# A change to a kernel

A Trainium2 kernel in raw Bass. Each change is traced through the code before it is run; then its result is given, and at the end why.

## The inputs

From the reference program:

~~~python
D_MODEL = 1024
BATCH = 1
SEQ = 256
DEPTH = 2
DEC_BATCH = 8
DEC_SEQ = 1
PAST_LEN = 2048
PAGE_SIZE = 128
N_EVEN = (DEPTH + 1) // 2
N_ODD = DEPTH // 2
ALPHA = (2 * DEPTH) ** 0.25
BETA = (8 * DEPTH) ** -0.25
LN_EPS = 1e-5
MIX_WIDTH = D_MODEL
A_HEADS = 4
A_DK = 128
A_DV = 128
A_WIDTH = A_HEADS * A_DV
A_CHUNK = 64
B_WIDTH = MIX_WIDTH - A_WIDTH
POOL_SIZES = (2, 4, 8, 16)
B_GROUPS = len(POOL_SIZES)
B_GW = B_WIDTH // B_GROUPS
POOL_CTX = max(POOL_SIZES) - 1
IN_A_WIDTH = 2 * A_HEADS * A_DK + 2 * A_WIDTH + B_WIDTH
C_HEADS = 16
C_KV_HEADS = 2
C_GROUP = C_HEADS // C_KV_HEADS
C_HD = 64
WINDOW = 128
C_SCALE = C_HD ** -0.5
IN_C_WIDTH = (C_HEADS + 2 * C_KV_HEADS) * C_HD
N_MEM = 256
M_HEADS = 4
M_HD = D_MODEL // M_HEADS
M_SCALE = M_HD ** -0.5
PEER_HEADS = 8
N_KEYS = 128
N_EXPERTS = N_KEYS * N_KEYS
PEER_DQ = 256
PEER_TOPK = 16
PEER_BLOCK = 128
kernel_name = 'hybrid_hgrn2_pool_swa_peer_step'
F32 = jnp.float32
~~~

The reference program's inputs, by name, type and shape:

~~~text
x_prompt: float32 [1, 256, 1024]
x_sample: float32 [8, 1, 1024]
mem_prompt: float32 [1, 256, 1024]
state_hgrn: float32 [1, 8, 4, 128, 128]
state_pool: float32 [1, 8, 15, 512]
cache_swa_k: float32 [1, 8, 128, 2, 64]
cache_swa_v: float32 [1, 8, 128, 2, 64]
cache_mem_k: float32 [2, 8, 256, 4, 256]
cache_mem_v: float32 [2, 8, 256, 4, 256]
w_in_a: float32 [1, 1024, 2560]
hgrn_gamma: float32 [2, 512]
hgrn_norm_g: float32 [1, 512]
pool_w: float32 [1, 4, 128, 128]
pool_scale: float32 [1, 512]
w_out_a: float32 [1, 1024, 1024]
w_in_c: float32 [1, 1024, 1280]
attn_sinks: float32 [1, 16]
w_out_c: float32 [1, 1024, 1024]
mem_wq: float32 [2, 1024, 1024]
mem_wkv: float32 [2, 1024, 2048]
mem_wo: float32 [2, 1024, 1024]
peer_wq: float32 [2, 1024, 2048]
peer_subkeys: float32 [2, 8, 2, 128, 128]
peer_u: float32 [2, 16384, 1024]
peer_v: float32 [2, 16384, 1024]
ln_g: float32 [2, 3, 1024]
ln_b: float32 [2, 3, 1024]
~~~

## The kernel

This version passes the check below. Parts that the changes do not touch are left out, as marked.

~~~python
from contextlib import ExitStack
import concourse.bass as bass
from concourse import mybir
F32 = mybir.dt.float32
F32R = mybir.dt.float32r
F16 = mybir.dt.float16
U32 = mybir.dt.uint32
ALU = mybir.AluOpType
ACT = mybir.ActivationFunctionType
AX = mybir.AxisListType.X
P = 128
D = 1024
DC = D // P
TP = 256
TS = 8
T = TP + TS
# ... lines 17 to 26 left out
KV = 2
HEADS_C = 16
HD = 64
MH = 4
MHD = 256
NMEM = 256
# ... lines 33 to 37 left out
HC = DC // 2
KEYS_LATER = 3
# ... lines 40 to 44 left out
def hybrid_step(nc, io):
    with ExitStack() as top:
        step = Step(nc, io, top)
        with ExitStack() as body:
            for layer in range(LAYERS):
# ... lines 50 to 57 stand in the diff
                    step.open_caches(layer, attn)
                    query = attention_to_peer_query(step, layer, block)
                peer(step, layer, block, query)
        step.store_result()
class Step:
    def __init__(self, nc, io, top):
        self.nc, self.io = nc, io
# ... lines 65 to 70 left out
        self.mixed, operand_lo = self.pair("mixed_T", [P, DC, T], "operand_lo", [P, DC, T])
        self.operand = (operand_hi, operand_lo)
        self.later = None
        self.squares, self.slab_hi = self.pair("squares", [P, DC, T], "slab_hi", [P, 2, DC, P])
        self.ps = top.enter_context(nc.psum_tensor("banks", [P, 8, 512], F32))
        self.slab_ready = [nc.alloc_semaphore(f"slab_ready{s}") for s in range(SLOTS)]
        self.product_done = nc.alloc_semaphore("projection_product_done")
        self.slab_hi_ready = nc.alloc_semaphore("projection_slab_hi_ready")
# ... lines 79 to 85 stand in the diff
        self.stored = nc.alloc_semaphore("outputs_stored")
        self.constants_ready = nc.alloc_semaphore("constants_ready")
# ... lines 88 to 91 left out
        self.stores = 0
# ... lines 93 to 96 left out
        for layer in range(LAYERS):
# ... lines 98 to 122 left out
    def sem(self, name):
        s = self.nc.alloc_semaphore(name)
        self.layer_sems.append(s)
        return s
    def link(self, engine, name, instruction, wait=True):
        sem = {"vector": self.vector_done, "scalar": self.scalar_done, "gpsimd": self.gpsimd_done}[name]
# ... lines 129 to 132 left out
    def store(self, engine, dst, src):
        self.stores += 1
        engine.dma_start(dst, src).then_inc(self.stored, 16)
# ... lines 136 to 160 left out
        self.mem_v = self.sb(f"mem_v{layer}", [P, NMEM // P, D], ctx=ctx)
# ... lines 162 to 172 left out
    def store_result(self):
        nc, io = self.nc, self.io
        with nc.Block("result", no_gpsimd_drain=True) as block:
            @block.sync
            def _(sp):
                sp.wait_ge(self.stored, 16 * self.stores)
# ... lines 179 to 181 left out
def split_high(step, act, n):
    nc, k = step.nc, step.split_number[n]
    step.wait_slab(act, n)
    for g in range(2):
        if n - 2 in step.split_number:
            if g == 0:
                act.wait_ge(step.half_product_done, step.split_number[n - 2] + 1)
            else:
                act.wait_ge(step.product_done, step.product_count(n - 2))
        cs = slice(g * HC, (g + 1) * HC)
        nc.scalar.activation(step.slab_hi[:, (k + 1) % 2, cs], step.slab(n)[:, cs], ACT.Copy).then_inc(step.slab_hi_ready, 1)
def split_low(step, engine, n, halves):
    nc, k = step.nc, step.split_number[n]
    for g in halves:
        cs = slice(g * HC, (g + 1) * HC)
        engine.wait_ge(step.slab_hi_ready, 2 * k + g + 1)
        (nc.gpsimd if engine is nc.gpsimd else nc.vector).tensor_tensor(
            step.ring_lo[:, n % SLOTS, cs], step.slab(n)[:, cs], step.slab_hi[:, (k + 1) % 2, cs].bitcast(F32),
            ALU.subtract).then_inc(step.slab_lo_ready[g], 1)
def slabs_split(step, pool, n, halves=(0,)):
    for g in halves:
        pool.wait_ge(step.slab_lo_ready[g], step.split_number[n] + 1)
def product(step, pe, n, bank, s_part=None, operand=None, width=T, between=None, s_from=0, s_ahead=None):
    nc, k = step.nc, step.split_number[n]
    xh, xl = operand or step.operand
    wh, wl = step.slab_hi[:, (k + 1) % 2], step.ring_lo[:, n % SLOTS]
    out = step.ps[:, bank, 0:width]
    for c in range(DC):
        if c % HC == 0:
            pe.wait_ge(step.slab_lo_ready[c // HC], k + 1)
# ... lines 212 to 218 stand in the diff
        if c == HC - 1:
            last.then_inc(step.half_product_done, 1)
        if between is not None and c == between[0]:
            between[1]()
    last.then_inc(step.product_done, 1)
QUERY_BANKS = 6
MEAN_BANK, VAR_BANK = 6, 7
class Fold:
    def __init__(self, step, layer, which, count, room, split=0, chunks=0, operand=None, first_bank=3, mixed=(None, None)):
        self.operand, self.first_bank = operand or step.operand, first_bank
        self.mixed_written, self.ahead_split = mixed
        self.step, self.layer, self.which, self.count, self.split, self.chunks = step, layer, which, count, split, chunks
        self.base = step.used
        self.query = self.base + DC
# ... lines 233 to 254 left out
        self.read = step.sem(f"query_chunk_read_{tag}")
# ... lines 256 to 263 left out
    def tensor(self, pe, late=None):
        step, nc = self.step, self.step.nc
        mean, var = step.ps[:, MEAN_BANK, 0:T], step.ps[:, VAR_BANK, 0:T]
        later = (step.later[:, 0], step.later[:, 1])
        def mean_product():
            pe.wait_ge(self.added, DC - 2)
            nc.tensor.matmul(mean, step.mean_d, self.total, start=True, stop=False)
            pe.wait_ge(self.res, DC)
            nc.tensor.matmul(mean, step.mean_d, step.x[:, DC - 1, :], start=False, stop=True).then_inc(self.mean, 1)
        for j in range(DC):
            if j >= 3:
                pe.wait_ge(self.res, j - 2)
            product(step, pe, self.base + j, j % 3, self.mixed_lo if j == 0 and self.chunks < DC else None, self.operand,
                    between=late if j == 0 else None, s_from=self.chunks, s_ahead=self.ahead_split if j == 0 else None)
        for k in range(self.count):
            if k == 0 and self.first_bank < 3:
                pe.wait_ge(self.res, DC - 3 + self.first_bank - 1)
            if k >= QUERY_BANKS:
                pe.wait_ge(self.cols, k - QUERY_BANKS + 1)
                pe.wait_ge(self.read, k - QUERY_BANKS + 1)
            product(step, pe, self.query + k, self.bank(k), self.scaled_lo if k == 0 else None, later, TX,
                    (3, mean_product) if k == 0 else None)
            if k == 1:
                for j in range(DC):
# ... lines 288 to 294 stand in the diff
            split_high(step, act, self.base)
        for c in range(self.chunks, DC):
            if self.mixed_written is not None:
                act.wait_ge(self.mixed_written, 2 * c + 2)
# ... lines 299 to 304 stand in the diff
            split_high(step, act, self.base + j + 2)
            act.wait_ge(self.res, j + 1)
            nc.scalar.activation(step.later[:, 0, j, 0:T], step.x[:, j, :], ACT.Identity,
                                 scale=self.g(j)).then_inc(self.scaled_hi, 1)
# ... lines 309 to 311 left out
        def columns(k):
            act.wait_ge(step.product_done, step.product_count(self.query + k))
            nc.scalar.activation(self.columns[:, k, :], step.ps[:, self.bank(k), T:TX], ACT.Copy,
                                 scale=scale).then_inc(self.cols, 1)
        def shift(k):
            act.wait_ge(self.corrected, k + 1)
            nc.scalar.activation(result(k), result(k), ACT.Identity, bias=self.columns[:, k, 1:2]).then_inc(self.shifted, 1)
# ... lines 319 to 347 left out
    def vector(self, dve, result, scale, after, ready=None):
        step, nc = self.step, self.step.nc
        hi, lo = step.operand
        for c in range(self.chunks, DC):
            dve.wait_ge(self.mixed_hi, c + 1 - self.chunks)
            nc.vector.tensor_tensor(lo[:, c, :], step.mixed[:, c, :], hi[:, c, :].bitcast(F32),
                                    ALU.subtract).then_inc(self.mixed_lo, 1)
# ... lines 355 to 357 left out
        nc.vector.tensor_tensor(step.later[:, 1, :, T:TX], step.ln[:, self.sub].rearrange("p w c -> p c w"),
                                step.later[:, 0, :, T:TX].bitcast(F32), ALU.subtract)
        if not self.split:
            split_low(step, dve, self.base + 1, (1,))
        if ready is not None:
            dve.wait_ge(ready, DC)
        scaled = lambda j: (dve.wait_ge(self.scaled_hi, j + 1),
                            nc.vector.scalar_tensor_tensor(out=step.later[:, 1, j, 0:T], in0=step.x[:, j, :], scalar=self.g(j),
                                                           in1=step.later[:, 0, j, 0:T].bitcast(F32), op0=ALU.mult,
                                                           op1=ALU.subtract).then_inc(self.scaled_lo, 1))
        for j in range(DC):
# ... lines 369 to 379 left out
        for j in range(DC):
            nc.vector.tensor_tensor(step.x[:, j, :], step.x[:, j, :], mean, ALU.subtract).then_inc(self.centred, 1)
# ... lines 382 to 386 left out
        nc.vector.tensor_scalar(self.rstd_q, step.rstd[:], scale, None, ALU.mult).then_inc(self.rstd_ready, 1)
# ... lines 388 to 391 left out
        def correct(k):
            dve.wait_ge(self.cols, k + 1)
            nc.vector.tensor_tensor(result(k), step.ps[:, self.bank(k), 0:T], self.rstd_q, ALU.mult).then_inc(self.read, 1)
            dve.wait_ge(self.read, k + 1)
            nc.vector.scalar_tensor_tensor(out=result(k), in0=self.minus_mean, scalar=self.columns[:, k, 0:1],
                                           in1=result(k), op0=ALU.mult, op1=ALU.add).then_inc(self.corrected, 1)
# ... lines 398 to 411 left out
        step, nc = self.step, self.step.nc
# ... lines 413 to 427 left out
def attention_to_peer_query(step, layer, block):
    nc, io, ps = step.nc, step.io, step.ps
    L = f"_{layer}"
# ... lines 431 to 438 stand in the diff
    flat = step.big[:].rearrange("p n t -> p (n t)")
# ... lines 440 to 449 left out
    xh, xl = step.operand
    scale = MHD ** -0.5
    nothing = lambda n: None
    query = lambda k: step.q[:, k, :]
# ... lines 454 to 457 left out
    with ExitStack() as c1:
# ... lines 459 to 493 left out
        turn_bank = lambda h: ps[:, (1, 2)[h % 2], :]
# ... lines 495 to 503 stand in the diff
                    step.load_values(sp, layer, EARLY_VALUES[j - 2 * DC], 0)
            for b in LATE_VALUES:
                if b == 0:
                    sp.wait_ge(first.shifted, DC)
# ... lines 508 to 513 left out
        def _(pool):
            first.gpsimd(pool)
            pool.wait_ge(step.product_done, step.product_count(first.base + DC - 1))
            nc.clear_and_free_semaphores(step.mixer_sems)
            nc.gpsimd.memset(own, 0.0).then_inc(s_zero, 1)
            pool.wait_ge(first.rstd_ready, 3)
# ... lines 520 to 531 left out
        def _(pe):
            def scores(h):
                pe.wait_ge(first.shifted, 2 * h + 2)
                pe.wait_ge(first.read, 3 + h)
# ... lines 536 to 581 left out
            def sample_values(k):
# ... lines 583 to 588 left out
                for m in range(2):
                    for h in range(MH):
                        last = nc.tensor.matmul(ps[h * NR:(h + 1) * NR, 6, 0:MHD], left(b, h, m),
                                                cv[:, b, m, h * MHD:(h + 1) * MHD],
# ... lines 593 to 599 stand in the diff
            sample_scores(0)
            sample_scores(1)
# ... lines 602 to 627 left out
        def _(act):
# ... lines 629 to 636 left out
            def head_copy(h):
                act.wait_ge(s_t, h + 1)
                if h >= 2:
                    act.wait_ge(s_o, h - 1)
                nc.scalar.activation(pt[:, h % 2].rearrange("p a b -> p (a b)"), turn_bank(h), ACT.Copy).then_inc(s_pt, 1)
            def head_high(h):
                act.wait_ge(s_o, h + 1)
                if h == 0:
# ... lines 645 to 651 stand in the diff
                                 ACT.Copy).then_inc(s_sq, 1)
            head_exp(0)
            head_exp(1)
            head_copy(0)
# ... lines 656 to 658 left out
            nc.scalar.activation(ss[:], ps[:, 6, 0:NMEM], ACT.Exp, bias=ssm[:, 0:1], accum_out=ssm[:, 1:2]).then_inc(s_se, 1)
# ... lines 660 to 674 left out
            def normed(n):
                j = n - 1
                if 0 <= j < DC:
# ... lines 678 to 681 left out
                    nc.scalar.activation(xh[:, j, :], step.x[:, j, :], ACT.Copy).then_inc(s_xh, 1)
# ... lines 683 to 692 left out
        def _(dve):
# ... lines 694 to 734 left out
            nc.vector.tensor_tensor(decoded(lo), turned, decoded(hi).bitcast(F32), ALU.subtract).then_inc(s_ol, 1)
            head_low(3)
            split_low(step, dve, second.base + 1, (1,))
            def scaled_and_low(n):
# ... lines 739 to 741 left out
                if 0 <= j < DC:
                    dve.wait_ge(s_xh, j + 1)
                    nc.vector.tensor_tensor(xl[:, j, :], step.x[:, j, :], xh[:, j, :].bitcast(F32),
                                            ALU.subtract).then_inc(s_xl, 1)
# ... lines 746 to 749 left out
class MemoryProducts:
    def __init__(self, step, layer, base, mem, bank):
        self.step, self.base, self.mem, self.bank_of = step, base, mem, bank
        self.values_T = None
        self.read = step.sem(f"memory_chunk_copied{layer}")
        self.copied = step.sem(f"memory_value_chunk_copied{layer}")
# ... lines 756 to 765 stand in the diff
        nc = self.step.nc
        pe.wait_ge(self.copied, k - DC + 1)
        for m in range(NMEM // P):
            last = nc.tensor.transpose(self.bank(k)[:, NMEM + m * P:NMEM + (m + 1) * P],
                                       self.values_T[:, k % 2, m * P:(m + 1) * P], self.step.ident)
        last.then_inc(self.turned, 1)
    def copy(self, act, k):
        step, nc = self.step, self.step.nc
        act.wait_ge(step.product_done, step.product_count(self.base + k))
        if k < DC:
            nc.scalar.activation(step.mem_k[:, k, :], self.bank(k)[:, 0:NMEM], ACT.Copy).then_inc(self.read, 1)
        else:
            nc.scalar.activation(self.values_T[:, k % 2, :], self.bank(k)[:, 0:NMEM], ACT.Copy).then_inc(self.copied, 1)
    def copy_transposed(self, act, k):
        if k < DC:
            return
        step, nc = self.step, self.step.nc
        act.wait_ge(self.turned, k - DC + 1)
# ... lines 784 to 790 stand in the diff
    base = step.used
    with ExitStack() as ctx:
# ... lines 793 to 799 left out
        sg = sb("silu_g", [P, NP + NS])
        out_h = sb("hgrn_out", [P, NP + NS])
# ... lines 802 to 805 left out
        ng = sb("norm_gain", [P, H4])
# ... lines 807 to 812 left out
        mem, mem_lo = step.pair("memory_T", [P, DC, NMEM], "memory_lo", [P, DC, NMEM], ctx)
# ... lines 814 to 850 left out
        def operand(dve, i):
# ... lines 852 to 863 left out
        memory = MemoryProducts(step, layer, base + 20, (mem_hi, mem_lo), 4)
        memory.values_T = values_T
        with ExitStack() as c1, nc.Block("mixer_in", no_gpsimd_drain=True) as block:
# ... lines 867 to 882 left out
            xh, xl = step.operand
# ... lines 884 to 897 left out
            def _(pool):
# ... lines 899 to 905 left out
                for j in range(22):
                    split_low(step, pool, base + j, (0,))
                    if j in late_loads:
                        dst, src, landed = late_loads[j]
# ... lines 910 to 992 left out
            def _(dve):
# ... lines 994 to 1016 left out
                def decays(n):
# ... lines 1018 to 1026 left out
                    elif n == H4 + 1:
                        dve.wait_ge(s_b, H4)
                        chunks = lambda ap: ap[:, 0:NP].rearrange("p (n t) -> p n t", t=CHUNK)
                        ends = chunks(cum)[:, :, CHUNK - 1:CHUNK].to_broadcast([P, NP // CHUNK, CHUNK])
                        nc.vector.tensor_tensor(chunks(kd), ends, chunks(cum), ALU.subtract).then_inc(s_kd, 1)
# ... lines 1032 to 1039 left out
                for j, what in enumerate(order):
# ... lines 1041 to 1053 left out
                    for lo, hi, a, b in ((0, TP, h * TP, (h + 1) * TP), (TP, T, NP + h * TS, NP + (h + 1) * TS)):
# ... lines 1055 to 1057 left out
                        else:
                            dst = qs if what == "q" else sg
                            last = nc.vector.tensor_tensor(dst[:, a:b], sj[:, lo:hi], ps[:, j % 4, lo:hi], ALU.mult)
# ... lines 1061 to 1067 stand in the diff
            sq_s = sb("sample_squares", [P, NS], c1)
            pooled = sb("pooled", [P, H4, T], c1)
            sums = sb("sample_window_sums", [P, H4, TS], c1)
            tok_v = sb("token_major_values", [P, 2, H4 * P], c1)
# ... lines 1072 to 1104 left out
            s_pool = step.sem("pooled_ready")
            s_py = step.sem("pool_product_ready")
            s_pc = step.sem("pool_product_copied")
# ... lines 1108 to 1113 stand in the diff
            cell = lambda h, t: slice(h * TP + t * P, h * TP + (t + 1) * P)
            half_of = lambda b: slice(512 * b, 512 * (b + 1))
# ... lines 1116 to 1119 left out
            def _(sp):
                for k in range(2 * DC):
# ... lines 1122 to 1126 left out
                    if k < DC:
                        sp.wait_ge(memory.read, k + 1)
                        step.store(sp, io["mem_k_out"][layer, :, k, :], step.mem_k[:, k, :])
                    if k == DC:
                        sp.wait_ge(s_st, 2)
                        step.store(sp, io["hgrn_prompt"], state[:, 1, :, :])
# ... lines 1133 to 1140 stand in the diff
                    memory.product(pe, k)
                    memory.transpose(pe, k - 1)
# ... lines 1143 to 1224 left out
                    if h % 2:
                        last.then_inc(s_o, 1)
# ... lines 1227 to 1245 stand in the diff
                    split_high(step, act, base + k + 2)
                    memory.copy(act, k)
                    memory.copy_transposed(act, k - 1)
                def pool_copy(g):
                    act.wait_ge(s_py, g + 1)
                    nc.scalar.activation(step.mixed[:, H4 + g, :], ps[:, 6, 0:T], ACT.Copy,
                                         scale=psc[:, g:g + 1]).then_inc(s_pc, 1)
# ... lines 1253 to 1282 left out
                high_and_copy(11)
                pool_copy(2)
                for b in range(2):
                    act.wait_ge(s_ms, b + 1)
# ... lines 1287 to 1298 stand in the diff
                    cs = slice(half * NS // 2, (half + 1) * NS // 2)
                    pool.wait_ge(s_row, 1)
# ... lines 1301 to 1304 left out
                def own_queries():
                    nc.gpsimd.memset(fg[:, 0:NS * 32], 0.0).then_inc(s_oz, 1)
                    pool.wait_ge(s_oz, 1)
                    nc.gpsimd.tensor_copy(diagonal_q, by_fours(qs[:, NP:NP + NS])).then_inc(s_oq, 1)
# ... lines 1309 to 1317 left out
                src, skipped, first = u_ext, 0, 0
                for g in range(H4):
# ... lines 1320 to 1322 left out
                    dst, without = wins[g % 2], g % 2
                    if g:
                        pool.wait_ge(s_win, g)
                    nc.gpsimd.tensor_tensor(dst[:, g - without:, first:], src[:, g - skipped:, first:],
                                            src[:, g - skipped:, first - shift:W - shift], ALU.add).then_inc(s_win, 1)
                    pool.wait_ge(s_win, g + 1)
                    step.link(pool, "gpsimd", nc.gpsimd.tensor_tensor(
                        pooled[:, g, 0:TP], dst[:, g - without, CTX:], inv[:, g, 0:TP], ALU.mult))
                    src, skipped = dst, without
                nc.gpsimd.tensor_tensor(pooled[:, :, 0:TP], pooled[:, :, 0:TP], u_ext[:, :, CTX:],
                                        ALU.subtract).then_inc(s_pool, 1)
                for k in range(7 + H4, 2 * DC + 2):
                    low(k, (0, 1))
                slabs_split(step, pool, base + 2 * DC + 1, (0, 1))
                pool.wait_ge(s_pool, 2)
            @block.vector
            def _(dve):
                link = lambda ins, wait=True: step.link(dve, "vector", ins, wait)
                def masked(n, bank, mask):
                    dve.wait_ge(s_pd, n + 1)
                    if n == 0:
                        nc.vector.tensor_tensor(squares_of(att), squares_of(two_banks(bank)),
                                                mask.unsqueeze(1).to_broadcast([P, NP // P, P]), ALU.mult).then_inc(s_mk, 1)
# ... lines 1346 to 1370 left out
                def sample_windows():
# ... lines 1372 to 1376 left out
                    nc.vector.tensor_tensor(pooled[:, :, TP:T], sums[:], s_ext[:, :, :, CTX],
                                            ALU.subtract).then_inc(s_pool, 1)
                operand(dve, 0)
                difference(dve, 2)
                nc.vector.tensor_tensor(qe[:], qs[:, 0:NP], ecum[:], ALU.mult).then_inc(s_qe, 1)
# ... lines 1382 to 1384 left out
                first = tiles(kd)[:, :, 0, :]
                nc.vector.tensor_tensor(first, first, end_of[:, :, 1].to_broadcast([P, 2 * H4, CHUNK]), ALU.mult).then_inc(s_sc, 1)
# ... lines 1387 to 1401 left out
                for i in range(NL):
# ... lines 1403 to 1406 left out
                        difference(dve, i + NB)
                    sample_state(i + 2)
# ... lines 1409 to 1416 stand in the diff
                    link(nc.vector.tensor_tensor(out_h[:, half_of(b)], ps[:, 2 + b, :], sq[:, half_of(b)], ALU.mult))
                    for h in (2 * b, 2 * b + 1):
                        gated(h, slice(0, TP), h * TP, (h + 1) * TP)
                dve.wait_ge(s_sd, 3)
# ... lines 1421 to 1428 stand in the diff
    nc, io, ps = step.nc, step.io, step.ps
    base = step.used
    with ExitStack() as ctx:
# ... lines 1432 to 1440 left out
        mem, mem_lo = step.pair("memory_T1", [P, DC, NMEM], "memory_lo1", [P, DC, NMEM], ctx)
# ... lines 1442 to 1499 left out
        base = step.used
        with ExitStack() as c1:
# ... lines 1502 to 1515 left out
            s_oc = step.sem("window_output_copied")
# ... lines 1517 to 1529 left out
            s_soT = step.sem("sample_output_transposed")
# ... lines 1531 to 1541 stand in the diff
                for dst, name in ((kx[:, :, :, 0:P - 1], "window_k"), (vx[0:P - 1], "window_v")):
                    pool.dma_start(dst, io[name]).then_inc(windows_ready, 16)
# ... lines 1544 to 1560 left out
            def _(sp):
# ... lines 1562 to 1565 left out
                for k in range(2 * DC):
                    step.load_until(sp, base + k + 1 + SLOTS)
                    if k < DC:
                        sp.wait_ge(memory.read, k + 1)
                        step.store(sp, io["mem_k_out"][layer, :, k, :], step.mem_k[:, k, :])
                    if k == DC:
                        sp.wait_ge(windows_ready, 32)
                        sp.wait_ge(s_k, 1)
# ... lines 1574 to 1581 stand in the diff
                    e, j, kv = h % 2, h // 2, h // (HEADS_C // KV)
                    rows = slice(e * HD, (e + 1) * HD)
# ... lines 1584 to 1596 left out
                def values(h):
# ... lines 1598 to 1600 left out
                    if h >= 2:
                        pe.wait_ge(s_oc, h - 1)
# ... lines 1603 to 1642 left out
                for h in range(HEADS_C):
# ... lines 1644 to 1647 left out
                    if h + 2 < HEADS_C:
                        scores(h + 2)
                    transposes(h)
                    if h in SAMPLE_AT:
# ... lines 1652 to 1658 stand in the diff
                link = lambda ins, wait=True: step.link(dve, "vector", ins, wait)
                dve.wait_ge(late, 32)
# ... lines 1661 to 1680 left out
                def head_out(h):
# ... lines 1682 to 1684 left out
                    nc.vector.tensor_copy(step.mixed[rows, h // 2, 0:TP], ps[rows, 4 + h % 2, 0:TP]).then_inc(s_oc, 1)
                def sample(h):
                    if h == SAMPLE_AT[0]:
                        dve.wait_ge(s_ss, 1)
                        link(nc.vector.tensor_reduce(sm[:, 0:1], between, AX, ALU.max, negate=True))
                        nc.vector.tensor_scalar(sm[:, 0:1], sm[:, 0:1], nsnk[:, HEADS_C:], None, ALU.min).then_inc(s_sm, 1)
# ... lines 1691 to 1695 left out
                    elif h == SAMPLE_AT[3]:
                        dve.wait_ge(s_soT, 1)
                        o = between.rearrange("p (b k e j) -> p k e j b", b=TS, k=KV, e=2)
                        dst = step.mixed[:].rearrange("p (k j) t -> p k j t", k=KV)
# ... lines 1700 to 1722 left out
            def _(act):
# ... lines 1724 to 1732 left out
                def head_copy(h):
                    act.wait_ge(s_t, h + 1)
                    if h >= 2:
                        act.wait_ge(s_o, h - 1)
                    nc.scalar.activation(pt[:, h % 2, :], ps[:, 2 + h % 2, 0:3 * P], ACT.Copy).then_inc(s_pt, 1)
                def sample(h):
                    if h == SAMPLE_AT[0]:
                        act.wait_ge(s_sm, 1)
                        nc.scalar.activation(ss[:], between, ACT.Exp, bias=sm[:, 0:1], accum_out=sm[:, 1:2])
                        nc.scalar.activation(sm[:, 2:3], sm[:, 0:1], ACT.Exp, bias=snk[:, HEADS_C:]).then_inc(s_se, 1)
# ... lines 1743 to 1750 left out
                def chunk_high(c):
                    act.wait_ge(s_sx, 1)
                    act.wait_ge(s_oc, 2 * c + 2)
                    nc.scalar.activation(xh[:, c, :], step.mixed[:, c, :], ACT.Copy).then_inc(s_xc, 1)
                for h in range(HEADS_C):
# ... lines 1756 to 1762 left out
                    if h:
                        head_copy(h - 1)
# ... lines 1765 to 1770 stand in the diff
                        for c in range(CHUNKS_AHEAD // 2):
                            chunk_high(c)
# ... lines 1773 to 1780 stand in the diff
    nc, io, ps = step.nc, step.io, step.ps
    L = f"_{layer}"
    with ExitStack() as ctx:
# ... lines 1784 to 1795 left out
        read, gated = peer_up(step, layer, block, big, qT, scratch, query, rows, gates, ahead)
        over, step.layer_sems = step.layer_sems, []
        peer_down(step, layer, block, big, rows, gates, ahead, read, gated, over)
PLAIN = 48
GROUP = 4
# ... lines 1801 to 1809 left out
def peer_up(step, layer, block, big, qT, scratch, query_part, row_index, row_gate, ahead):
    nc, io, ps = step.nc, step.io, step.ps
    L = f"_{layer}"
    base = step.used
    ub = step.slabs[base][1]
    query, keys_ready, s_xl, s_hi, first_hi = query_part
    keys = scratch[:, 0:2 * PH * P].rearrange("p (k n) -> p k n", n=P)
    xh, xl = step.operand
# ... lines 1818 to 1829 left out
    with ExitStack() as c1:
# ... lines 1831 to 1877 left out
        def _(pool):
            def split(i, s, first=False):
# ... lines 1880 to 1974 left out
        def _(act):
# ... lines 1976 to 1984 left out
            def gelu_in_parts(n):
                gated = GROUP * groups_before(n)
# ... lines 1987 to 2041 left out
        def _(dve):
# ... lines 2043 to 2171 left out
            for n in range(PLAIN, NKEYS):
                gated = GROUP * groups_before(n)
# ... lines 2174 to 2194 left out
def peer_down(step, layer, block, big, row_index, row_gate, ahead, s_read, s_gated, over):
    nc, io, ps = step.nc, step.io, step.ps
    L = f"_{layer}"
    base = step.used
# ... lines 2199 to 2215 left out
    with ExitStack() as c1:
# ... lines 2217 to 2239 left out
        s_xc = step.sem("x_tokens_copied" + L)
# ... lines 2241 to 2441 left out
class TokenNorm:
    FIRST_BANK = 4
    def __init__(self, step, layer, z, small, next_slab):
        self.step, self.layer, self.z, self.small, self.next_slab = step, layer, z, small, next_slab
# ... lines 2446 to 2473 left out
        step = self.step
# ... lines 2475 to 2479 left out
    def vector(self, dve):
        step, nc, z = self.step, self.step.nc, self.z
        xh, xl = step.operand
# ... lines 2483 to 2525 left out
    def tensor(self, pe):
        step, nc, z = self.step, self.step.nc, self.z
        def decoded(chunks):
            for j in chunks:
                nc.tensor.transpose(self.bank(j)[:, TP:T], z[2][:, j * P:(j + 1) * P], step.ident[0:TS, 0:TS])
        def turn(t, chunks):
            for j in chunks:
                last = nc.tensor.transpose(self.bank(j)[:, t * P:(t + 1) * P], z[t][:, j * P:(j + 1) * P], step.ident)
                if t:
                    last.then_inc(self.turned, 1)
        low_half, high_half = range(HC), range(HC, DC)
        pe.wait_ge(self.decoded, 1)
        decoded(low_half)
        pe.wait_ge(self.normed_a, 1)
        turn(0, low_half)
        pe.wait_ge(self.sums, 4)
        decoded(high_half)
        pe.wait_ge(self.normed_a, 2)
        turn(0, high_half)
        pe.wait_ge(self.normed_v, 1)
        turn(1, low_half)
        pe.wait_ge(self.normed_a, 3)
        turn(1, high_half)
        if self.next_slab is None:
            return
        n = self.next_slab
        k = step.split_number[n]
        xh, xl = step.operand
        wh, wl = step.slab_hi[:, (k + 1) % 2], step.ring_lo[:, n % SLOTS]
        out = step.ps[:, self.FIRST_BANK, 0:T]
        for g in range(2):
            pe.wait_ge(step.slab_lo_ready[g], k + 1)
        for c in range(DC):
            pe.wait_ge(self.hi_a if c % 2 else self.hi_v, c // 2 + 1)
            nc.tensor.matmul(out, wh[:, c, :], xh[:, c, :], start=(c == 0), stop=False)
            last = nc.tensor.matmul(out, wl[:, c, :], xh[:, c, :], start=False, stop=False)
            pe.wait_ge(self.lo_v if c % 2 else self.lo_p, c // 2 + 1)
            last = nc.tensor.matmul(out, wh[:, c, :], xl[:, c, :], start=False, stop=(c == DC - 1))
            if c == HC - 1:
                last.then_inc(step.half_product_done, 1)
        last.then_inc(step.product_done, 1)
    def scalar(self, act):
        step, nc, z = self.step, self.step.nc, self.z
        xh, xl = step.operand
        def deviation(t):
            stats, mv, std, shift = self.small(t)
            act.wait_ge(self.var, t + 1)
            nc.scalar.activation(std, mv[:, 1:2], ACT.Sqrt, bias=step.eps).then_inc(self.std, 1)
        def normed(t, halves):
            stats, mv, std, shift = self.small(t)
            act.wait_ge(self.shift, t + 1)
            for g in halves:
                half = z[t][:, self.halves[g]]
                nc.scalar.activation(half, half, ACT.Identity, scale=std, bias=shift).then_inc(self.normed_a, 1)
        nc.scalar.preload_act_table(ACT.Sqrt)
        if self.next_slab is not None:
            split_high(step, act, self.next_slab)
            split_high(step, act, self.next_slab + 1)
        deviation(0)
        normed(0, range(2))
        deviation(1)
        normed(1, (1,))
        for c in range(DC // 2):
            j = 2 * c
            act.wait_ge(self.turned, j + 1)
            nc.scalar.activation(step.x[:, j, :], self.bank(j), ACT.Identity, scale=self.g(j), bias=self.b(j)).then_inc(self.xa, 1)
            if self.next_slab is not None:
                act.wait_ge(self.xv, c + 1)
                nc.scalar.activation(xh[:, j + 1, :], step.x[:, j + 1, :], ACT.Copy).then_inc(self.hi_a, 1)
    def gpsimd(self, pool):
        step, nc = self.step, self.step.nc
        xh, xl = step.operand
# ... lines 2598 to 2637 left out
def kernel(**inputs):
# ... lines 2639 to 2662 left out
    first = (part, [wc[:, :nq]] + dup)
    outs = (a["w_out_a"][0], a["w_out_c"][0])
    cols = []
    for layer in range(LAYERS):
# ... lines 2667 to 2684 left out
    io = {k: nc.dram_tensor(f"in_{k}", v.shape, F32, kind="ExternalInput").ap() for k, v in arrays.items()}
    for k, shape in _OUTS.items():
        io[k] = nc.dram_tensor(f"out_{k}", shape, F32, kind="ExternalOutput").ap()
# ... lines 2688 to 2705 left out
~~~

## The check

Each version is built for the chip and then run in the instruction-level simulator with its race detector on. The run must end, and the outputs must be finite and agree with the reference within bounds. A version can fail by a data race, a semaphore race, a deadlock, NaN or inf, wrong values, a read of memory that it has not written, or a refusal by the build. The simulator fills memory that was never written with NaN and refuses most reads of bytes that still belong to an earlier tile.

## Change 1, to the kernel above

~~~diff
--- before.py
+++ after.py
@@ -50,8 +50,7 @@
                 with ExitStack() as attn:
                     step.open_attention(layer, attn)
                     if layer == 0:
-                        hgrn_pool_mixer(step, layer)
-                        block = body.enter_context(nc.Block("attention_to_end", no_gpsimd_drain=True))
+                        block = hgrn_pool_mixer(step, layer, body)
                     else:
                         window_mixer(step, layer, block)
                     step.mixer_sems, step.layer_sems = step.layer_sems, []
@@ -79,7 +78,7 @@
         self.slab_lo_ready = [nc.alloc_semaphore(f"projection_slab_lo{g}_ready") for g in range(2)]
         self.half_product_done = nc.alloc_semaphore("projection_half_product_done")
         self.split_number = {}
-        self.mixed_split = (None, None)
+        self.mixed_split, self.mixed_ahead, self.memory = (None, None), 0, None
         self.u_split = nc.alloc_semaphore("u_half_slab_split")
         self.u_product = nc.alloc_semaphore("u_half_product_done")
         self.v_split = nc.alloc_semaphore("v_half_slab_split")
@@ -212,7 +211,7 @@
         if s_part is not None and c >= s_from:
             pe.wait_ge(s_part, c + 1 - s_from)
         if s_ahead is not None and c < s_from:
-            pe.wait_ge(s_ahead, c + 1)
+            pe.wait_ge(s_ahead, s_from - HC + c + 1 if s_from == DC and c < HC else c + 1)
         nc.tensor.matmul(out, wh[:, c, :], xh[:, c, :], start=(c == 0), stop=False)
         nc.tensor.matmul(out, wh[:, c, :], xl[:, c, :], start=False, stop=False)
         last = nc.tensor.matmul(out, wl[:, c, :], xh[:, c, :], start=False, stop=(c == DC - 1))
@@ -288,7 +287,7 @@
                     pe.wait_ge(self.squared, j + 1)
                     last = nc.tensor.matmul(var, step.mean_d, self.squares[:, j, :], start=(j == 0), stop=(j == DC - 1))
                 last.then_inc(self.var, 1)
-    def scalar(self, act, result, scale, after, before_last=None):
+    def scalar(self, act, result, scale, after, before_last=None, first_copy=None):
         step, nc = self.step, self.step.nc
         hi = step.operand[0]
         if not self.split:
@@ -299,6 +298,8 @@
             nc.scalar.activation(hi[:, c, :], step.mixed[:, c, :], ACT.Copy).then_inc(self.mixed_hi, 1)
         nc.scalar.activation(step.later[:, 0, :, T:TX], step.ln[:, self.sub].rearrange("p w c -> p c w"),
                              ACT.Copy).then_inc(self.mixed_hi, 1)
+        if first_copy is not None:
+            first_copy()
         if not self.split:
             split_high(step, act, self.base + 1)
         for j in range(DC):
@@ -431,8 +432,7 @@
     ck, cv = step.cache
     NR = P // MH
     NQ = 2 * PH
-    first = Fold(step, layer, 0, DC, cv[:].rearrange("p b m d -> p (b m d)"), 2, CHUNKS_AHEAD if layer % 2 else 0,
-                 mixed=step.mixed_split)
+    first = Fold(step, layer, 0, DC, cv[:].rearrange("p b m d -> p (b m d)"), 2, step.mixed_ahead, mixed=step.mixed_split)
     step.used += 2 * DC
     at = lambda name, shape, offset, dt=F32: nc.alloc_sbuf_tensor_at(name + L, shape, dt, offset=step.attention_at + offset)
     step.big = at("expert_activations", [P, NKEYS, T], 0)
@@ -495,9 +495,13 @@
         value_bank = lambda h: ps[:, (3, 4)[h % 2], :]
         @block.sync
         def _(sp):
-            sp.wait_ge(step.stored, 16 * step.stores)
             for j in range(2 * DC):
                 step.load_until(sp, first.base + j + 1 + SLOTS)
+                if j == 1:
+                    sp.wait_ge(step.memory.read, 2 * DC)
+                    step.store(sp, io["mem_v_out"][layer], step.mem_v[:])
+                if j == KEYS_LATER:
+                    sp.wait_ge(step.stored, 16 * step.stores)
                 if j >= KEYS_LATER and j - KEYS_LATER < TS:
                     step.load_keys(sp, layer, j - KEYS_LATER)
                 if j >= 2 * DC - len(EARLY_VALUES):
@@ -593,7 +597,7 @@
                                                 start=(k + m == 0), stop=(k == TS - 1 and m == 1))
                 if k == TS - 1:
                     last.then_inc(s_vs, 1)
-            first.tensor(pe)
+            first.tensor(pe, (3, lambda: step.memory.transpose(pe, 2 * DC - 1)))
             scores(0)
             scores(1)
             pe.wait_ge(s_sq, 1)
@@ -645,7 +649,7 @@
                     act.wait_ge(s_ks, 1)
                 nc.scalar.activation(hi[:, 2 * h:2 * h + 2, 0:TP], value_bank(h).rearrange("p (d t) -> p d t", d=2),
                                      ACT.Copy).then_inc(s_oh, 1)
-            first.scalar(act, query, scale, nothing)
+            first.scalar(act, query, scale, nothing, first_copy=lambda: step.memory.copy_transposed(act, 2 * DC - 1))
             act.wait_ge(s_zero, 1)
             act.wait_ge(first.shifted, DC)
             nc.scalar.activation(own_row, step.q[:, :, TP:T].rearrange("p (h c) b -> p b h c", h=MH),
@@ -756,10 +760,11 @@
         self.turned = step.sem(f"memory_value_chunk_transposed{layer}")
     def bank(self, k):
         return self.step.ps[:, self.bank_of + k % 2, :]
-    def product(self, pe, k):
+    def product(self, pe, k, turn=None):
         if k >= 2:
             pe.wait_ge(self.read, k - 1)
-        product(self.step, pe, self.base + k, self.bank_of + k % 2, None, self.mem, NMEM)
+        product(self.step, pe, self.base + k, self.bank_of + k % 2, None, self.mem, NMEM,
+                None if turn is None else (2, lambda: self.transpose(pe, turn)))
     def transpose(self, pe, k):
         if k < DC:
             return
@@ -784,7 +789,7 @@
         out = step.mem_v[:, :, (k - DC) * P:(k - DC + 1) * P]
         nc.scalar.activation(out, self.bank(k)[:, NMEM:2 * NMEM].rearrange("p (m f) -> p m f", m=NMEM // P),
                              ACT.Copy).then_inc(self.read, 1)
-def hgrn_pool_mixer(step, layer):
+def hgrn_pool_mixer(step, layer, body):
     nc, io, ps = step.nc, step.io, step.ps
     H4 = HEADS_A
     NP, NS = H4 * TP, H4 * TS
@@ -1061,7 +1066,8 @@
                     last.then_inc(s_use, 1)
         step.used += 20
         base = step.used
-        with ExitStack() as c1, nc.Block("mixer_attention", no_gpsimd_drain=True) as block:
+        block = body.enter_context(nc.Block("mixer_attention_to_end", no_gpsimd_drain=True))
+        with ExitStack() as c1:
             NL = len(LEVELS)
             att, part = lf[:, 0:NP], out_h[:, 0:NP]
             sq = ecum
@@ -1108,6 +1114,11 @@
             s_sq = step.sem("head_squares_ready")
             s_ms = step.sem("head_mean_ready")
             s_sd = step.sem("head_deviation_ready")
+            s_mg = step.sem("sample_mixed_written")
+            s_xc = step.sem("mixed_chunk_hi_ready")
+            s_xs = step.sem("mixed_chunk_split")
+            xh, xl = step.operand
+            step.mixed_split, step.mixed_ahead, step.memory = (None, s_xs), DC, memory
             tiles = lambda ap: ap[:, 0:NP].rearrange("p (n c t) -> p n c t", c=2, t=CHUNK)
             two_banks = lambda b: ps[:, b:b + 2, :].rearrange("p b f -> p (b f)")
             squares_of = lambda ap: ap.rearrange("p (n t) -> p n t", t=P)
@@ -1133,8 +1144,6 @@
                     if k == 2 * DC - 3:
                         sp.wait_ge(s_kv, SPREAD)
                         step.store(sp, io["hgrn_sample"], s0[:])
-                sp.wait_ge(memory.read, 2 * DC)
-                step.store(sp, io["mem_v_out"][layer], step.mem_v[:])
             @block.tensor
             def _(pe):
                 def memory_pair(k):
@@ -1227,19 +1236,18 @@
                 pool_product(1)
                 pe.wait_ge(s_sr, 1)
                 nc.tensor.transpose(ps[:, 7, P:2 * P], rows_s[:], step.ident).then_inc(s_sT, 1)
-                memory_pair(11)
+                memory.product(pe, 11)
+                memory.transpose(pe, 10)
                 pool_product(2)
                 for b in range(2):
                     pe.wait_ge(s_sq, b + 1)
                     nc.tensor.matmul(ps[:, b, :], step.mean_head, sq[:, half_of(b)], start=True, stop=True).then_inc(s_ms, 1)
                 pe.wait_ge(s_sq, 3)
                 nc.tensor.matmul(sample_mean, step.mean_head, sq_s[:], start=True, stop=True).then_inc(s_ms, 1)
-                memory_pair(12)
+                memory.product(pe, 12, 11)
                 pool_product(3)
-                memory_pair(13)
-                memory_pair(14)
-                memory_pair(15)
-                memory.transpose(pe, 2 * DC - 1)
+                for k in range(13, 2 * DC):
+                    memory.product(pe, k, k - 1)
             @block.scalar
             def _(act):
                 def high_and_copy(k):
@@ -1287,12 +1295,25 @@
                     nc.scalar.activation(sq[:, half_of(b)], ps[:, b, :], ACT.Sqrt, bias=step.eps).then_inc(s_sd, 1)
                 act.wait_ge(s_ms, 3)
                 nc.scalar.activation(sq_s[:], sample_mean, ACT.Sqrt, bias=step.eps).then_inc(s_sd, 1)
-                high_and_copy(12)
+                def turned_and_high(k):
+                    memory.copy_transposed(act, k - 1)
+                    split_high(step, act, base + k + 2)
+                    memory.copy(act, k)
+                def chunk_high(c):
+                    nc.scalar.activation(xh[:, c, :], step.mixed[:, c, :], ACT.Copy).then_inc(s_xc, 1)
+                turned_and_high(12)
                 pool_copy(3)
-                high_and_copy(13)
-                high_and_copy(14)
-                high_and_copy(15)
-                memory.copy_transposed(act, 2 * DC - 1)
+                turned_and_high(13)
+                act.wait_ge(s_pc, H4)
+                chunk_high(4)
+                chunk_high(5)
+                turned_and_high(14)
+                chunk_high(6)
+                chunk_high(7)
+                turned_and_high(15)
+                act.wait_ge(s_mg, 1)
+                for c in range(H4):
+                    chunk_high(c)
             @block.gpsimd
             def _(pool):
                 def block_values(half):
@@ -1409,8 +1430,8 @@
                     if i == 3:
                         sample_windows()
                 def gated(h, dst, a, b):
-                    nc.vector.scalar_tensor_tensor(out=step.mixed[:, h, dst], in0=out_h[:, a:b], scalar=ng[:, h:h + 1],
-                                                   in1=sg[:, a:b], op0=ALU.mult, op1=ALU.mult)
+                    return nc.vector.scalar_tensor_tensor(out=step.mixed[:, h, dst], in0=out_h[:, a:b], scalar=ng[:, h:h + 1],
+                                                          in1=sg[:, a:b], op0=ALU.mult, op1=ALU.mult)
                 for b in range(2):
                     dve.wait_ge(s_sd, b + 1)
                     link(nc.vector.reciprocal(sq[:, half_of(b)], sq[:, half_of(b)]))
@@ -1421,8 +1442,14 @@
                 link(nc.vector.reciprocal(sq_s[:], sq_s[:]))
                 link(nc.vector.tensor_tensor(by_fours(out_h[:, NP:NP + NS]), sample_T, by_fours(sq_s[:]), ALU.mult))
                 for h in range(H4):
-                    gated(h, slice(TP, T), NP + h * TS, NP + (h + 1) * TS)
+                    last = gated(h, slice(TP, T), NP + h * TS, NP + (h + 1) * TS)
+                last.then_inc(s_mg, 1)
+                for n, c in enumerate((4, 5, 6, 7, 0, 1, 2, 3)):
+                    dve.wait_ge(s_xc, n + 1)
+                    nc.vector.tensor_tensor(xl[:, c, :], step.mixed[:, c, :], xh[:, c, :].bitcast(F32),
+                                            ALU.subtract).then_inc(s_xs, 1)
         step.used += 16
+        return block
 SAMPLE_AT = (4, 6, 8, 10)
 CHUNKS_AHEAD = 6
 def window_mixer(step, layer, block):
@@ -1531,11 +1558,12 @@
             s_sx = step.sem("sample_output_in_mixed")
             s_xc = step.sem("window_mixed_chunk_hi_ready")
             s_xs = step.sem("window_mixed_chunk_split")
-            step.mixed_split = (s_oc, s_xs)
+            step.mixed_split, step.mixed_ahead = (s_oc, s_xs), CHUNKS_AHEAD
             between = ps[:, 5, 0:P]
             xh, xl = step.operand
             memory = MemoryProducts(step, layer, base, (mem_hi, mem_lo), 6)
             memory.values_T = sb("memory_values_T1", [P, 2, NMEM], c1)
+            step.memory = memory
             QK = ((0, P), (P, 3 * P))
             @block.gpsimd
             def _(pool):
@@ -1574,8 +1602,6 @@
                         step.store(sp, io["window_k_sample"], kx[0:HD])
                         sp.wait_ge(s_vrow, 16)
                         step.store(sp, io["window_v_sample"], vx[:, :, :, 0:HD])
-                sp.wait_ge(memory.read, 2 * DC)
-                step.store(sp, io["mem_v_out"][layer], step.mem_v[:])
             @block.tensor
             def _(pe):
                 def scores(h):
@@ -1652,7 +1678,6 @@
                         pe.wait_ge((s_se, s_spc, s_sor, s_sx)[SAMPLE_AT.index(h)], 1)
                     if h:
                         values(h - 1)
-                memory.transpose(pe, 2 * DC - 1)
                 values(HEADS_C - 1)
             @block.vector
             def _(dve):
@@ -1765,6 +1790,8 @@
                     sample(h)
                     split_high(step, act, base + h + 2)
                     memory.copy(act, h)
+                    if h == HEADS_C - 1:
+                        head_copy(h)
                     if h:
                         memory.copy_transposed(act, h - 1)
                     if h == HEADS_C - 2:
@@ -1773,8 +1800,6 @@
                     elif h == HEADS_C - 1:
                         for c in range(CHUNKS_AHEAD // 2, CHUNKS_AHEAD):
                             chunk_high(c)
-                memory.copy_transposed(act, 2 * DC - 1)
-                head_copy(HEADS_C - 1)
         step.used += 16
 TILES = ((0, P), (P, TP))
 def peer(step, layer, block, query):
~~~

### Trace

1. Hunks in order.
- Driver: the layer-0 mixer opens and returns the long-lived block, so the boundary before attention goes.
- `Step`: fields `mixed_ahead` and `memory`.
- `product`: the `s_ahead` count is permuted when `s_from == DC`.
- `Fold.scalar`: `first_copy` hook.
- Attention: chunk count from `step.mixed_ahead`; SP stores `mem_v` at `j == 1` and waits `stored` at `j == 3`; PE takes the last value transpose inside the first product; ACT copies it in `first_copy`.
- `MemoryProducts.product`: optional `turn`, a transpose after c == 2.
- hgrn mixer: merged block, `s_mg`, `s_xc`, `s_xs`, PE and ACT tails reordered, DVE writes `xl`.
- Window mixer: `memory` published, tail transpose, copy and store removed, `head_copy(15)` moved up.

2. Layer-0 PE/ACT tail, as a possible deadlock. `read` counts 8 key copies, then one per `copy_transposed`. `product(12, turn 11)` waits `read >= 11`, given by `copy_transposed(10)`; its partner transpose stays on PE right after `memory.product(pe, 11)`, and the ACT copy belongs to `high_and_copy(11)`. Inside product 12, transpose 11 waits `copied >= 4`, from `copy(11)`, also there. ACT `turned_and_high(12)` starts with `copy_transposed(11)`, `turned >= 4`, supplied after c == 2. Nothing in product 12 needs ACT's later lines: its slab was split at k = 10.

3. Middle and last trips. Product 13 waits `read >= 12` (`copy_transposed(11)`, just done); transpose 12 waits `copied >= 5`, from `copy(12)` at the end of `turned_and_high(12)`. Product 15 waits `read >= 14`, from `copy_transposed(13)` in trip 14; transpose 14 waits `copied >= 7`, from `copy(14)`. ACT trip 15 then waits `turned >= 7`, splits slab base+17, copies 15. `split_high(base+17)` needs the half and then the whole of product 15, already free to run. No cycle.

4. Banks of that tail. Product 15 writes bank 5, transpose 14 the upper half of bank 4. Could ACT be in bank 4? `copied >= 7` says its read of bank 4 finished; the next read waits `turned >= 7`. Product 15 enters bank 5 only after `copy_transposed(13)` left it. The Trainium skill's PSUM page clears accumulate bits per bank, so a transpose starting in bank 4 does not touch the open group in bank 5.

5. Chunk splits in layer 0. ACT waits `s_pc >= H4` before `chunk_high(4)`; all four pool copies precede it. Chunks 0 to 3 wait `s_mg`, attached to the last sample `gated`. The prompt columns are written earlier on DVE. The PSUM page gives strict FIFO for this queue, and the signal rides on the last engine instruction. DVE then waits `s_xc >= n + 1` for 4,5,6,7,0,1,2,3, exactly ACT's order, and writes `xl`. Both operands are SBUF fp32-wide and start at partition 0. `xh`, `xl` were last read by products of the earlier block `mixer_in`, which has ended; scratch use of them in omitted lines cannot be checked.

6. The reader: `s_from = 8`, so c = 0..3 wait 8 - 4 + c + 1 = 5,6,7,8 and c = 4..7 wait c + 1 = 5,6,7,8. Chunk 0 is the fifth increment and chunk 4 the first. Correct. Layer 1 has `s_from = 6` and keeps c + 1. With 8 chunks, `s_part` is None and both Fold chunk loops are empty; `mixed_hi` still gets its one increment from the `later` activation. The DVE wait for it lies in lines 355 to 357, left out; the loop above uses `c + 1 - self.chunks`, so counts there are already relative to `chunks`.

7. Does product `first.base` collide in bank 0 without a block boundary? ACT reads bank 0 for `s_sd`; DVE waits `s_sd`, reads banks 2 and 3, then runs `gated` and raises `s_mg`. PE's first matmul waits `s_xs >= 5`, which follows `s_mg`. Those reads of banks 0 to 3 are therefore over, and so is the sample read before `s_mg`. Bank 6's last `pool_copy` precedes `s_xc` 1.

8. The late transpose, layer 0: index 15 goes to bank 5 after c == 3 of product 0 in bank 0, after `copied >= 8`. ACT's `first_copy` waits `turned >= 8`. PE reaches c == 3 needing `s_xs` 8, from ACT work ahead of Fold. ACT's `split_high(base + 1)` is skipped because `split` is 2, so slabs 0 and 1 are already split. No cycle. The transpose comes after `half_product_done` is attached, and `last` in `product` is not disturbed. Bank 5 is next written by a query product, after slabs that ACT splits behind `first_copy`.

9. Layer 1: bank 7 is used instead, free until the variance sums. Product 0's first four chunks need `s_xs` 1..4, from `chunk_high(0..3)` before Fold. ACT's chunks 6 and 7 wait `s_oc` 14 and 16, so `values(15)` must run first; it precedes `first.tensor` on PE, and its `head_copy(15)` is now before `copy_transposed(14)`. `head_copy(15)` needs `s_t >= 16` and `s_o >= 14`: `transposes(15)` and `values(13)`. PE's printed iteration 15 has `transposes(15)` before `values(14)`, and neither needs `copy_transposed(14)`. Its memory product needs `read >= 14`, i.e. `copy_transposed(13)`, from ACT's trip 14. Closed.

10. SP. At `j == 1` it waits `memory.read >= 16`, reached at `first_copy`, which needs only product 0. Slab 1 is already loaded. At `j == 3` the Python count `step.stores` includes the new store, so `stored` covers it before `load_keys`. Formerly the wait stood ahead of the loads; the first Fold products use slabs loaded before it either way.

11. Is the clear of `mixer_sems` ordered with SP's wait on `memory.read`? Pool clears after product `first.base + 7`. SP loads slab `base + 2 + SLOTS` at `j == 2`, after its wait. If `SLOTS <= 5`, product 7 depends on a load behind that wait and the clear is ordered. `SLOTS` is left out, so this stays a modest risk. The ACT and PE waits on `turned`, `copied` and `s_xs` precede product 7 through `split_high` and PE order; DVE's `s_xc` waits feed PE.

12. Memory freed with `c1` and `ctx`. `cv` may now cover hgrn tensors, and Fold's `room` is `cv`. Residual work follows product 0's completion, which comes after the late transpose on PE, hence after the last read of `values_T`, all memory products and all gated reads. ACT's earlier write to `later[..., T:TX]` follows `s_mg` and product 15, leaving `values_T` and outgoing stores as possible live neighbours; where `later` sits is left out. `load_keys` at `j == 3` follows loads of recycled slots. Pool's `own` memset waits product 7.

13. No printed line gives a fault. The riskiest new access is PE's read of `xl` in product 0 without the old block boundary, closed by `pe.wait_ge(s_ahead, s_from - HC + c + 1 ...)`. Remaining doubt is address overlap or a clear race in omitted lines. The forecast is a pass.

Verdict before the run: it passes the check (chance of passing: 73 in 100).

### Result

The version failed with a semaphore race.

~~~text
SemaphoreRace: DVE (I-4337) increments semaphore 107:projection_slab_lo1_ready from 38 to 39 and is not ordered after Pool (I-2105)'s wait for it >= 38, which can be met by Pool (I-2102) (incremented it to 38) and also by this update: on hardware the wait may pass after either.
~~~

## Trying a fix

Layer 0's mixer has 20 + 16 products; slab `base + 17` is the first Fold's second slab, so its half 1 is count 38. Pool makes that increment and then waits for it in `slabs_split(step, pool, base + 2 * DC + 1, (0, 1))`. DVE's increment to 39 is likely the next slab's `split_low` in left-out lines of `Fold.vector`. Its high part follows product `first.base`, whose wait needs only 37. Merging the blocks through `body.enter_context` removed the barrier that ordered DVE after Pool. PE's wait for 38 in product `first.base + 1` is open in the same way. DVE must follow Pool's 38th increment: waiting for that count at its mixer tail serves both waits, whereas deleting Pool's wait would leave PE's. Half 0 at this hand-over likely stays on Pool.

~~~diff
--- before.py
+++ after.py
@@ -1449,4 +1449,5 @@
                     nc.vector.tensor_tensor(xl[:, c, :], step.mixed[:, c, :], xh[:, c, :].bitcast(F32),
                                             ALU.subtract).then_inc(s_xs, 1)
+                slabs_split(step, dve, base + 2 * DC + 1, (1,))
         step.used += 16
         return block
~~~

DVE's increment to 39 now follows the 38 increments that the Pool and PE waits count. No cycle shows: Pool's last split needs ACT's `turned_and_high(15)`, which precedes the chunk copies DVE has already awaited, and nothing printed there needs DVE's later work. No count or space changes. What remains is a second fault from the lost barrier, such as reused memory, the semaphore clear or another hand-over in left-out lines; a pass is still the likelier result. Chance of passing: 74 in 100.

The patched version passed the check.

The pass confirms that DVE's wait closes the reported race; no chip run was made. It cures the fault: both counted waits are protected. Placed at the mixer tail, the wait also holds DVE's earlier Fold work until Pool's last split; by the same rule a wait just before DVE's first Fold split would serve too. The try's words on that split and on half 0 rest on left-out lines.

## Why change 1 failed

An increment that a wait did not count is safe when it is ordered after the wait, or after the increments that the wait counted; it races when it is ordered after neither and the wait can also be met by it. That is how the check judges a wait for at least a count. Before the change, the end of the mixer's own block stood between Pool's last split and `Fold.vector`.

A chip could be harmed too (not run): PE's `pe.wait_ge(step.slab_lo_ready[c // HC], k + 1)` for Fold's second slab could pass on DVE's increment and read unfinished `ring_lo`.

The trace in hindsight. Step 8 came closest: "ACT's `split_high(base + 1)` is skipped because `split` is 2, so slabs 0 and 1 are already split." The skip shows that ACT issues the high halves earlier; it does not show that Pool has finished the second slab's low half before DVE adds to the same semaphore. Steps 7 and 12 tested the lost boundary for banks and memory. No step tested the counters that different engines increment on its two sides.

The printed code gives the clue: Pool's tail runs `low(k, (0, 1))`, while Fold gives half 1 to DVE in `split_low(step, dve, self.base + 1, (1,))`, a line that this Fold skips because its `split` is 2 but that shows which engine takes the half. The printed `split_low` waits for `slab_hi_ready`, not for the earlier count of the semaphore it raises. Asking which engine may add first points to the race, although the racing increment itself is in left-out lines.

Step 11 looked for a semaphore race, but at the clear of `mixer_sems`. The patched version leaves that clear as it was and passes. The wait that step 13 quotes orders `xl`, not `ring_lo`, and the doubt it leaves, "address overlap or a clear race in omitted lines", does not include this counter.

To carry over. When a block boundary is removed, list each cumulative semaphore that different engines increment on its two sides, and check, for each wait that does not count the later engine's first increment, that this increment is ordered after the wait or after the increments that the wait counts.
